# A change to a kernel

A Trainium2 kernel in Tile for eight cores. Each change is traced through the code before it is run; then its result is given, and at the end why.

## The inputs

From the reference program:

~~~python
D_MODEL = 1024
BATCH = 1
SEQ = 1024
DEPTH = 1
D_MIX = D_MODEL
RET_WIDTH = D_MIX // 2
RET_HEADS = 4
RET_HEAD_DIM = RET_WIDTH // RET_HEADS
RET_CHUNK = 128
ROPE_BASE = 10000.0
SSM_WIDTH = D_MIX - RET_WIDTH
SSM_GROUP = 16
SSM_GROUPS = SSM_WIDTH // SSM_GROUP
SSM_STATE = 64
DT_MIN = 1e-3
DT_MAX = 1e-1
D_FF = 4 * D_MODEL
NORM_EPS = 1e-6
IN_COLS = 4 * RET_WIDTH + SSM_WIDTH
kernel_name = "hymba_retnet_s5_sandwich_block"
_first_inputs = setup_float32
~~~

The reference program's inputs, by name, type and shape, before any split over the cores:

~~~text
x: bfloat16 [1, 1024, 1024]
norm_mix_pre: bfloat16 [1, 1024]
norm_mix_post: bfloat16 [1, 1024]
w_in: bfloat16 [1, 1024, 2560]
ret_gn_gain: bfloat16 [1, 512]
ssm_lambda_re: bfloat16 [1, 32, 64]
ssm_lambda_im: bfloat16 [1, 32, 64]
ssm_log_dt: bfloat16 [1, 32]
ssm_b_re: bfloat16 [1, 32, 64, 16]
ssm_b_im: bfloat16 [1, 32, 64, 16]
ssm_c_re: bfloat16 [1, 32, 16, 64]
ssm_c_im: bfloat16 [1, 32, 16, 64]
ssm_d: bfloat16 [1, 512]
w_glu: bfloat16 [1, 512, 1024]
w_out: bfloat16 [1, 1024, 1024]
norm_mlp_pre: bfloat16 [1, 1024]
norm_mlp_post: bfloat16 [1, 1024]
w_ff1: bfloat16 [1, 1024, 4096]
w_ff2: bfloat16 [1, 4096, 1024]
~~~

## The kernel

This version passes the check below. Parts that the changes do not touch are left out, as marked.

~~~python
import math
import ml_dtypes
import numpy as np
from concourse import bass, mybir
from concourse.masks import make_identity
from concourse.kernels.custom_comms.operand import DstId, remote_transfer
from concourse.libnrt import (
    TRN2_NUM_CORES_PER_NODE,
    PhysicalAddress,
    get_dma_mask_from_physical,
    logical_to_physical_core_id,
)
NODE = TRN2_NUM_CORES_PER_NODE
G8 = [list(range(8))]
BF = mybir.dt.bfloat16
F32 = mybir.dt.float32
ALU = mybir.AluOpType
ACTF = mybir.ActivationFunctionType
EPS = 1e-6
H = 4
NB = 64
NM = 9 + NB + 1
TWO_PI = 2.0 * math.pi
SIN_PI = 3.1415925
MAGIC = 12582912.0
QUAD = ("core_b", "hbm")
HP = ((0, 2), (2, 4), (4, 8))
GLUF = 2.0
# ... lines 29 to 63 left out
def _shared_constants():
    p = np.arange(128)
    mean4 = (p[:, None] % 32 == p[None, :] % 32) / 1024.0
    sel = p[:, None] % 32 == np.arange(32)[None, :]
    return np.concatenate([mean4, sel], axis=1).astype(np.float32)
def _arms(tc):
    for arm in tc.SwitchCoreId([mybir.EngineType.Pool], n=2 * NODE):
        rank = arm.logical % 8
        base = arm.logical - rank
        phys = [
            logical_to_physical_core_id(base + r, arm.node_id_4 & 1, trn_type="TRN2")
            for r in range(8)
        ]
        yield arm, rank, phys
def _masks(me, targets, per):
    taken, out = 0, []
    for t in targets:
        free = get_dma_mask_from_physical(me, t) & ~taken
        mine = [e for e in range(16) if free >> e & 1][:per]
        assert len(mine) == per
        m = sum(1 << e for e in mine)
        taken |= m
        out.append(m)
    return out
def _send(tcc, me, targets, per, sem, srcs, dsts):
    masks = _masks(me, targets, per)
    tr = []
    for t, m, s, d in zip(targets, masks, srcs, dsts):
        pa = PhysicalAddress.from_phys(t)
        tr.append(remote_transfer(dst_ids=[DstId(rid=pa.rid, pnc=pa.pnc)], dma_engine_mask=m,
                                  remote_sem=sem.sem, src=s, dst=d))
    tcc.remote_dma_fused(tr)
def kernel(tc, ins, outs):
    nc = tc.nc
    V, S, P, T = nc.vector, nc.scalar, nc.gpsimd, nc.tensor
# ... lines 99 to 104 left out
    with tc.sbuf_pool(name="main", bufs=1) as mp:
        pse = tc.psum_pool(name="ps", bufs=1)
        psp, nbank = pse.__enter__(), 4
        ep = tc.sbuf_pool(name="early", bufs=1)
        sb = ep.__enter__()
        def st(shape, dt, name):
            return sb.tile(shape, dt, name=name)
        def mt_(shape, dt, name):
            return mp.tile(shape, dt, name=name)
        def ps(shape, dt, name):
            return psp.tile(shape, dt, name=name, tag="bank", bufs=nbank)
        def bank4(name):
            return psp.tile([128, 4, 512], F32, name=name, tag="quad", bufs=1)
        def dep(dma, gate):
            tc.add_manual_dep(dma.ins, gate.ins.name, mybir.DependencyInfo(mybir.DependencyClass.Sync, mybir.DependencyReason.DATA))
# ... lines 120 to 130 left out
        S.activation(out=dum[:, 0:1], in_=zero1[:], func=ACTF.Exp)
# ... lines 132 to 134 left out
        S.dma_start(out=par[:, 0], in_=ins["ssm_lambda_re"][0].rearrange("(a b) p -> (b p) a", b=2))
        S.dma_start(out=par[:, 1], in_=ins["ssm_lambda_im"][0].rearrange("(a b) p -> (b p) a", b=2))
        pida = nc.scalar.partition_id()
        jqa = pida % 4
        identf = mt_([128, 128], F32, "identf")
        make_identity(nc, identf[:])
        identf = identf[:]
        ident = mt_([128, 128], BF, "ident")
        V.tensor_copy(out=ident[:], in_=identf)
# ... lines 144 to 148 left out
        wsrc = ins["w_in"][0].rearrange("(kt p) (b h c) -> p kt b h c", p=128, b=5, h=4)
        def wslice(b, jq):
            return wsrc[:, :, b, bass.ds(jq, 1), :].rearrange("p k h c -> p k (h c)")
        wu = st([128, 8, 128], BF, "wu")
        wkv = st([128, 2, 8, 128], BF, "wkv")
# ... lines 154 to 156 left out
        P.dma_start(out=gr[:, 0], in_=ins["norm_mix_pre"][0].rearrange("(k p) -> k p", p=128))
        P.dma_start(out=gr[:, 1], in_=ins["norm_mlp_pre"][0].rearrange("(k p) -> k p", p=128))
        mtt = st([128, NM], F32, "mtt")
        P.iota(mtt[:, 0:9], pattern=[[1, 9]], base=0, channel_multiplier=0, allow_small_or_imprecise_dtypes=True)
        mt = mtt[:]
        S.dma_start(out=mtt[:, 9:NM], in_=multc[bass.ds(pida // 4, 1)].rearrange("q p n -> (q p) n"))
        bri = st([128, 2, 4, 16], BF, "bri")
        P.dma_start(out=bri[:, 0], in_=ins["ssm_b_re"][0].rearrange("(a b) p c -> (b p) a c", b=2))
        P.dma_start(out=bri[:, 1], in_=ins["ssm_b_im"][0].rearrange("(a b) p c -> (b p) a c", b=2))
        cn = st([128, 2, 2, 64], BF, "cn")
        P.dma_start(out=cn[:, 0, 0], in_=ins["ssm_c_re"][0].rearrange("g c p -> (g c) p"))
        P.dma_start(out=cn[:, 1, 0], in_=ins["ssm_c_im"][0].rearrange("g c p -> (g c) p"))
# ... lines 169 to 171 left out
        cct = mt_([128, 140], F32, "cct")
# ... lines 173 to 175 left out
        wqg = st([128, 2, 8, 128], BF, "wqg")
# ... lines 177 to 182 left out
        wo = mt_([128, 8, 1024], BF, "wo")
        w1 = mt_([128, 8, 1024], BF, "w1")
        def rows(t, name, q):
            return nc.sync.dma_start(out=t[:, 2 * q:2 * q + 2], in_=ins[name][0, 256 * q:256 * q + 256].rearrange("(k p) c -> p k c", p=128))
        rows(wg, "w_glu", 0)
# ... lines 188 to 192 left out
        gpl = mt_([128, 256], BF, "gpl")
        gsrc = ins["norm_mlp_post"][0].rearrange("(b f) -> b f", b=4).unsqueeze(1).to_broadcast([4, 32, 256])
        nc.sync.dma_start(out=gpl[:], in_=gsrc)
        rows(wo, "w_out", 0)
        def warmup(n, wps=None):
            wps = ps([128, 512], F32, "wps")[:] if wps is None else wps
            for _ in range(n):
                T.matmul(wps, lhsT=ones[:], rhs=warm[:], start=True, stop=True)
        warmup(6)
        Bx = st([128, 2, 8, 128], BF, "Bx")
# ... lines 203 to 207 left out
        inb = mt_([128, 128], F32, "inb")
        P.memset(inb[:], 0.0)
        ins0 = mt_([128, 8], F32, "ins0")
        P.memset(ins0[:], 0.0)
        W = st([128, 2, 4, NB + 1], F32, "W")
        P.memset(W[:, :, :, 0], 0.0)
        mean4 = shct[:, 0:128]
        msg = st([128, 128], F32, "msg")
        msgs = st([128, 8], F32, "msgs")
        ym = mt_([128, 2, 4, 128], BF, "ym")
        hA = [mt_([128, 4, k1 - k0, 128], BF, "hA%d" % k0) for k0, k1 in HP]
        pr = mt_([128, 4, 4, 256], BF, "pr")
        fin = mt_([128, 4, 2, 4, 256], BF, "fin")
        x1l = mt_([128, 4, 256], BF, "x1l")
        e4l = mt_([128, 4], F32, "e4l")
        ccx = tc.collective(replica_groups=G8, sems=17,
                            shared_outs=[inb[:], ins0[:], ym[:], *[t[:] for t in hA], pr[:], fin[:], x1l[:], e4l[:]])
        cc = ccx.__enter__()
        s_mss, s_msr, s_yr, s_ys, s_x1, *s_rest = cc.sems
        s_h, s_part, s_fin = s_rest[:3], s_rest[3:8], s_rest[8:]
        gT_ps = ps([128, 2, 8], BF, "gT_ps")
        for q in range(2):
            T.transpose(out=gT_ps[:, q], in_=gr[:, q], identity=ident[0:8, 0:8])
        gT = mt_([128, 2, 8], F32, "gT")
        V.tensor_copy(out=gT[:], in_=gT_ps[:])
        xg = st([128, 8, 512], BF, "xg")
        def gain(k):
            if k not in (0, 2, 4):
                S.activation(out=xg[:, k], in_=xT[:, k], func=ACTF.Copy, scale=gT[:, 0, k:k + 1])
            else:
                V.tensor_scalar(out=xg[:, k], in0=xT[:, k], scalar1=gT[:, 0, k:k + 1], scalar2=None, op0=ALU.mult)
        dt = st([128, 4], F32, "dt")
        S.activation(out=dt[:], in_=par[:, 2], func=ACTF.Exp)
        gain(1)
        S.dma_start(out=wu[:], in_=wslice(4, jqa))
        gain(3)
        gain(0)
        pp = st([128, 16], F32, "pp")
        pa, pb, plr, pli = (pp[:, 4 * q:4 * q + 4] for q in range(4))
        V.tensor_scalar(out=plr, in0=par[:, 0], scalar1=-1e-4, scalar2=None, op0=ALU.min)
        V.tensor_copy(out=pli, in_=par[:, 1])
        V.tensor_tensor(out=pa, in0=plr, in1=dt[:], op=ALU.mult)
        V.scalar_tensor_tensor(out=pb, in0=pli, scalar=1.0 / TWO_PI, in1=dt[:], op0=ALU.mult, op1=ALU.mult)
        ea = st([128, 4, 9], F32, "ea")
        V.tensor_tensor(out=ea[:], in0=pa.unsqueeze(2).to_broadcast([128, 4, 9]), in1=mt[:, 0:9].unsqueeze(1).to_broadcast([128, 4, 9]), op=ALU.mult)
        S.activation(out=ea[:], in_=ea[:], func=ACTF.Exp)
        S.activation(out=dum[:, 1:2], in_=ea[:, 0, 0:1], func=ACTF.Sin)
        gram = bank4("gram")
        for kh in range(2):
            for n in range(4):
                for k in range(4 * kh, 4 * kh + 4):
                    xn = xT[:, k, 128 * n:128 * n + 128]
                    T.matmul(gram[:, n, 0:128], lhsT=xn, rhs=xn, start=(k == 0), stop=(k == 7))
            warmup(3)
        f = st([128, 4, 4], F32, "f")
        P.tensor_tensor(out=f[:, 0], in0=plr, in1=plr, op=ALU.mult)
        P.tensor_tensor(out=f[:, 1], in0=pli, in1=pli, op=ALU.mult)
        P.tensor_tensor(out=f[:, 0], in0=f[:, 0], in1=f[:, 1], op=ALU.add)
        D0 = st([128, 2, 4, NB + 1], F32, "D0")
        P.memset(D0[:], 0.0)
        def wrap_ops(t, k, act=False):
            turns = [
                lambda: S.activation(out=k, in_=t, func=ACTF.Copy, bias=MAGIC),
                lambda: S.activation(out=k, in_=k, func=ACTF.Copy, bias=-MAGIC),
            ] if act else [
                lambda: V.tensor_scalar(out=k, in0=t, scalar1=MAGIC, scalar2=MAGIC, op0=ALU.add, op1=ALU.subtract),
            ]
            return turns + [lambda: V.tensor_tensor(out=t, in0=t, in1=k, op=ALU.subtract)]
        def table_ops(m0, m1, name):
            n = m1 - m0
            th = st([128, 4, n], F32, "th" + name)
            thk = st([128, 4, n], F32, "thk" + name)
            sn = st([128, 4, n], F32, "sn" + name)
            cs = st([128, 4, n], F32, "cs" + name)
            ops = [lambda: (P if name == "b" else V).tensor_tensor(out=th[:], in0=pb.unsqueeze(2).to_broadcast([128, 4, n]),
                                                                   in1=mt[:, m0:m1].unsqueeze(1).to_broadcast([128, 4, n]), op=ALU.mult)]
            ops += wrap_ops(th[:], thk[:], act=(name == "b"))
            def sines():
                S.activation(out=cs[:], in_=th[:], func=ACTF.Sin, scale=SIN_PI)
                S.activation(out=sn[:], in_=th[:], func=ACTF.Sin, scale=2 * SIN_PI)
            def cos0():
                if name == "b":
                    S.activation(out=cs[:], in_=cs[:], func=ACTF.Square)
                else:
                    V.tensor_tensor(out=cs[:], in0=cs[:], in1=cs[:], op=ALU.mult)
            def cos1():
                V.tensor_scalar(out=cs[:], in0=cs[:], scalar1=-2.0, scalar2=1.0, op0=ALU.mult, op1=ALU.add)
# ... lines 295 to 298 left out
        csb, snb, opsb, sinesb, cosb0, cosb1 = table_ops(9, NM, "b")
# ... lines 300 to 302 left out
        V.reciprocal(out=f[:, 1], in_=f[:, 0])
        ops9[1]()
        ops9[2]()
        sines9()
        lp = st([128, 3, 4, 9], F32, "lp")
        P.tensor_tensor(out=f[:, 2], in0=plr, in1=f[:, 1], op=ALU.mult)
        P.tensor_tensor(out=f[:, 3], in0=pli, in1=f[:, 1], op=ALU.mult)
        ib = st([128, 4, 4, 16], F32, "ib")
        irb = f[:, 2].unsqueeze(2).to_broadcast([128, 4, 16])
        iib = f[:, 3].unsqueeze(2).to_broadcast([128, 4, 16])
        P.tensor_tensor(out=ib[:, 0], in0=bri[:, 0], in1=irb, op=ALU.mult)
        P.tensor_tensor(out=ib[:, 2], in0=bri[:, 1], in1=iib, op=ALU.mult)
        P.tensor_tensor(out=ib[:, 1], in0=bri[:, 1], in1=irb, op=ALU.mult)
        P.tensor_tensor(out=ib[:, 3], in0=bri[:, 0], in1=iib, op=ALU.mult)
        P.tensor_tensor(out=ib[:, 0], in0=ib[:, 0], in1=ib[:, 2], op=ALU.add)
        P.tensor_tensor(out=ib[:, 1], in0=ib[:, 1], in1=ib[:, 3], op=ALU.subtract)
        opsb[0]()
        for k in (2, 4, 5, 7, 6):
            gain(k)
        for ri in range(2):
            S.copy(out=cn[:, ri, 1], in_=cn[:, ri, 0])
        cos90()
        V.tensor_tensor(out=lp[:, 1], in0=ea[:], in1=sn9[:], op=ALU.mult)
        cos91()
        V.tensor_tensor(out=lp[:, 0], in0=ea[:], in1=cs9[:], op=ALU.mult)
        dk = st([128, 2, 4, 8], F32, "dk")
        V.tensor_tensor(out=dk[:], in0=lp[:, 0:2, :, 1:9], in1=lp[:, 0:2, :, 0:8], op=ALU.subtract)
        def kb(t, n, k0=0):
            return t[:, :, k0:k0 + n].rearrange("p g k -> p k g").unsqueeze(3).to_broadcast([128, n, 4, 16])
        def cb(t, n):
            return t.unsqueeze(1).to_broadcast([128, n, 4, 16])
        bt = st([128, 4, 8, 4, 16], F32, "bt")
        P.tensor_tensor(out=bt[:, 0], in0=kb(dk[:, 0], 8), in1=cb(ib[:, 0], 8), op=ALU.mult)
        ssn = st([128, 4], F32, "ssn")
        gj = st([128, 128], BF, "gj")
        rn = st([128, 4], F32, "rn")
        for n in range(4):
            V.tensor_tensor_reduce(out=gj[:], in0=gram[:, n, 0:128], in1=identf, scale=1.0 / 1024, scalar=EPS, op0=ALU.mult, op1=ALU.add,
                                   accum_out=ssn[:, n:n + 1])
        P.tensor_tensor(out=rn[:], in0=ssn[:], in1=nhalf[:], op=ALU.pow)
        opsb[1]()
        opsb[2]()
        S.copy(out=D0[:, :, :, 1:NB + 1], in_=ea[:, :, 8:9].unsqueeze(1).to_broadcast([128, 2, 4, NB]))
        V.tensor_tensor(out=bt[:, 1], in0=kb(dk[:, 1], 8), in1=cb(ib[:, 1], 8), op=ALU.mult)
        P.tensor_tensor(out=bt[:, 2], in0=kb(dk[:, 0], 8), in1=cb(ib[:, 1], 8), op=ALU.mult)
        V.tensor_tensor(out=bt[:, 3], in0=kb(dk[:, 1], 8), in1=cb(ib[:, 0], 8), op=ALU.mult)
# ... lines 349 to 354 left out
            V.tensor_tensor(out=Bv[sl, 0, :, :, h2, :], in0=bt[sl, 0], in1=bt[sl, 1], op=ALU.subtract)
        for h2 in range(2):
            (P if h2 else V).tensor_tensor(out=Bv[slice(64 * h2, 64 * h2 + 64), 1, :, :, h2, :], in0=bt[slice(64 * h2, 64 * h2 + 64), 2], in1=bt[slice(64 * h2, 64 * h2 + 64), 3], op=ALU.add)
        pu = [ps([128, 128], F32, "pu")[:] for _ in range(4)]
        un = st([128, 4, 128], BF, "un")
        for k in range(8):
            for n in range(4):
                T.matmul(pu[n], lhsT=xg[:, k, 128 * n:128 * n + 128], rhs=wu[:, k], start=(k == 0), stop=(k == 7))
        hs = [slice(64 * h2, 64 * h2 + 64) for h2 in range(2)]
        for n in range(4):
            S.activation(out=un[:, n], in_=pu[n], func=ACTF.Copy, scale=rn[:, n:n + 1])
        def proj(dst, w, ns):
            for n in ns:
                for k in range(8):
                    T.matmul(dst[:, n], lhsT=xg[:, k, 128 * n:128 * n + 128], rhs=w[:, k], start=(k == 0), stop=(k == 7))
        uT_ps = ps([128, 4, 128], BF, "uT_ps")
        for n in range(4):
            T.transpose(out=uT_ps[:, n], in_=un[:, n], identity=ident[:])
        uT = st([128, 512], BF, "uT")
        S.copy(out=uT[:], in_=uT_ps[:].rearrange("p a b -> p (a b)"))
        BT = st([128, 2, 8, 128], BF, "BT")
        pvq = bank4("pvq")
        u3 = uT[:].rearrange("p (n t) -> p n t", t=8)
        def bt_part(ri):
            bp = [ps([128, 4, 128], BF, "bp") for _ in range(2)]
            for k in range(8):
                T.transpose(out=bp[k // 4][:, k % 4], in_=Bx[:, ri, k], identity=ident[:])
            V.tensor_copy(out=BT[:, ri, 0:4], in_=bp[0][:])
            if ri:
                V.tensor_copy(out=BT[:, ri, 4:8], in_=bp[1][:])
            else:
                S.copy(out=BT[:, ri, 4:8], in_=bp[1][:])
        def pv_part(ri):
            for t in range(8):
                for g in range(4):
                    sl = slice(32 * g, 32 * g + 32)
                    T.matmul(pvq[:, g, NB * ri:NB * ri + NB], lhsT=BT[sl, ri, 7 - t], rhs=u3[sl, :, t], start=(t == 0), stop=(t == 7),
                             tile_position=(32 * g, 0))
        xkv = st([128, 4, 2, 64], BF, "xkv")
        vn = st([128, 4, 128], BF, "vn")
        vz = st([128, 4, 128], BF, "vz")
        kr = st([128, 4, 2, 64], BF, "kr")
        ta = st([128, 4, 2, 64], BF, "ta")
        tb_ = st([128, 4, 2, 64], BF, "tb_")
        def rotate(src, dst):
            V.tensor_tensor(out=ta[:], in0=src[:], in1=rope[:, :, 0:1].to_broadcast([128, 4, 2, 64]), op=ALU.mult)
            V.tensor_tensor(out=tb_[:], in0=src[:], in1=rope[:, :, 1:2].to_broadcast([128, 4, 2, 64]), op=ALU.mult)
            V.tensor_tensor(out=dst[:, :, 0], in0=ta[:, :, 0], in1=tb_[:, :, 1], op=ALU.subtract)
            V.tensor_tensor(out=dst[:, :, 1], in0=ta[:, :, 1], in1=tb_[:, :, 0], op=ALU.add)
        def flip(src, dst):
            fl = ps([128, 4, 128], BF, "fl")
            for n in range(4):
                T.transpose(out=fl[:, n], in_=src[:, n].rearrange("p a c -> p (a c)"), identity=ident[:])
            S.copy(out=dst[:], in_=fl[:])
        xq = st([128, 4, 2, 64], BF, "xq")
        qr = st([128, 4, 2, 64], BF, "qr")
        sg = st([128, 4, 128], BF, "sg")
        qT = st([128, 4, 128], BF, "qT")
        kT = st([128, 4, 128], BF, "kT")
        bt_part(0)
        ct_ps = ps([128, 2, 128], BF, "ct_ps")
        for ri in range(2):
            T.transpose(out=ct_ps[:, ri], in_=cn[:, ri].rearrange("p d s -> p (d s)"), identity=ident[:])
        opsb[3]()
        bt_part(1)
        sinesb()
        cosb0()
        cosb1()
        cst = st([128, 2, 4, 16], F32, "cst")
        for h2 in range(2):
            for ri in range(2):
                S.copy(out=cst[hs[h2], ri], in_=ct_ps[hs[h2], ri].rearrange("p (g b c) -> p g b c", g=4, b=2)[:, :, h2, :])
        for h2 in range(2):
            for ri in range(2):
                S.activation(out=Cx[hs[h2], ri, 0, :, 16 * h2:16 * h2 + 16], in_=cst[hs[h2], ri], func=ACTF.Copy, scale=1.0 - 2 * ri)
        rzz = st([128, 4], F32, "rzz")
        P.tensor_tensor(out=rz[:], in0=rn[:], in1=rn[:], op=ALU.mult)
        P.tensor_tensor(out=rzz[:], in0=rz[:], in1=cct[:, 128:132], op=ALU.mult)
        ctm = st([128, 4, 8, 4, 16], F32, "ctm")
        P.tensor_scalar(out=lp[:, 2], in0=lp[:, 1], scalar1=-1.0, scalar2=None, op0=ALU.mult)
        P.tensor_tensor(out=ctm[:, 0], in0=kb(lp[:, 0], 8, 1), in1=cb(cst[:, 0], 8), op=ALU.mult)
        P.tensor_tensor(out=ctm[:, 1], in0=kb(lp[:, 1], 8, 1), in1=cb(cst[:, 1], 8), op=ALU.mult)
        P.tensor_tensor(out=ctm[:, 2], in0=kb(lp[:, 2], 8, 1), in1=cb(cst[:, 0], 8), op=ALU.mult)
        P.tensor_tensor(out=ctm[:, 3], in0=kb(lp[:, 0], 8, 1), in1=cb(cst[:, 1], 8), op=ALU.mult)
        def cx_part(ri, h2):
            P.tensor_tensor(out=Cx[hs[h2], ri, 1:9, :, 16 * h2:16 * h2 + 16], in0=ctm[hs[h2], 2 * ri], in1=ctm[hs[h2], 2 * ri + 1], op=ALU.subtract)
        cx_part(0, 0)
        pk = ps([128, 4, 128], F32, "pk")
        pv_part(0)
        proj(pk, wkv[:, 0], (0,))
        pv_part(1)
        pv = pvq[:, :, 0:2 * NB].rearrange("p g (r n) -> p r g n", r=2)
        proj(pk, wkv[:, 0], (1, 2, 3))
        S.copy(out=xkv[:].rearrange("p n a c -> p n (a c)"), in_=pk[:])
        S.activation(out=dum[:, 0:1], in_=xkv[:, 0, 0, 0:1], func=ACTF.Gelu_apprx_tanh)
        m1 = sb.tile([128, 2, 4, NB], F32, name="m1", tag="A1")
        m2 = sb.tile([128, 2, 4, NB], F32, name="m2", tag="A2")
# ... lines 452 to 455 left out
        V.tensor_tensor(out=W[:, 0, :, 1:], in0=m1[:, 0], in1=m2[:, 1], op=ALU.add)
        V.tensor_tensor(out=W[:, 1, :, 1:], in0=m1[:, 1], in1=m2[:, 0], op=ALU.subtract)
        Z = st([128, 2, 4, NB + 1], F32, "Z")
        def scan():
            V.tensor_tensor_scan(out=Z[:].rearrange("p a b c -> p (a b c)"), data0=D0[:].rearrange("p a b c -> p (a b c)"),
                                 data1=W[:].rearrange("p a b c -> p (a b c)"), initial=0.0, op0=ALU.mult, op1=ALU.add)
        scan()
        V.tensor_copy(out=msgs[:].rearrange("p (a b) -> p a b", a=2), in_=Z[:, :, :, NB])
        for arm, rank, phys in _arms(tc):
            if rank < 4:
                _send(cc, phys[rank], [phys[rank + 4]], 8, s_mss, [msgs[:]], [ins0[:]])
            else:
                cc.wait_inc(s_mss, 8, acquire=[ins0[:]])
        for ri in range(2):
            for h2 in range(2):
# ... lines 471 to 474 left out
        S.copy(out=xq[:].rearrange("p n a c -> p n (a c)"), in_=pq[:])
# ... lines 476 to 481 left out
                             tile_position=(0, 32 * g))
        S.copy(out=Kb[:], in_=kp[:])
        pvv = ps([128, 4, 128], F32, "pvv")
        proj(pvv, wkv[:, 1], (0, 1, 2, 3))
        for n in range(4):
            S.activation(out=vz[:, n], in_=pvv[:, n], func=ACTF.Copy, scale=rzz[:, n:n + 1])
        rotate(xkv, kr)
        flip(kr, kT)
        rotate(xq, qr)
        flip(qr, qT)
        for n in range(4):
            S.activation(out=vn[:, n], in_=pvv[:, n], func=ACTF.Copy, scale=rz[:, n:n + 1])
        q2 = bank4("q2")
        pg = q2[:, 0].rearrange("p (n c) -> p n c", n=4)
        proj(pg, wqg[:, 1], (0,))
        sT_ps = ps([128, 4, 128], F32, "sT_ps")
        for n in range(4):
            T.matmul(sT_ps[:, n], lhsT=kT[:, n], rhs=qT[:, n], start=True, stop=True)
        sS = ps([128, 4, 128], F32, "sS")
        for n in range(4):
            for m in range(n + 1):
                T.matmul(sS[:, n], lhsT=kr[:, m].rearrange("p a c -> p (a c)"), rhs=vz[:, m], start=(m == 0), stop=(m == n))
        proj(pg, wqg[:, 1], (1,))
        V.scalar_tensor_tensor(out=Kb[:, 0], in0=shct[:, 128:160], scalar=dsk[:], in1=Kb[:, 0], op0=ALU.mult, op1=ALU.add)
        V.tensor_copy(out=W[:, :, :, 0], in_=ins0[:].rearrange("p (a b) -> p a b", a=2))
        scan()
        gate = V.tensor_copy(out=msg[:], in_=sS[:, 3])
        for arm, rank, phys in _arms(tc):
            if rank < 4:
                _send(cc, phys[rank], [phys[rank + 4]], 8, s_msr, [msg[:]], [inb[:]])
            else:
                cc.wait_inc(s_msr, 8, acquire=[inb[:]])
        for q in range(1, 4):
            d = rows(wo, "w_out", q)
            if q == 1:
                dep(d, gate)
        Rb = st([128, 3, 128], BF, "Rb")
        Ri = st([128, 4, 128], BF, "Ri")
        for n in range(3):
            S.activation(out=Rb[:, n], in_=sS[:, n], func=ACTF.Copy, scale=cct[:, 137 + n:138 + n])
        for n in range(4):
            S.activation(out=Ri[:, n], in_=inb[:], func=ACTF.Copy, scale=cct[:, 133 + n:134 + n])
        pY = ps([128, NB, 8], F32, "pY")
        for l in range(8):
            for g in range(4):
                sl = slice(32 * g, 32 * g + 32)
                T.matmul(pY[sl, :, l:8], lhsT=Kb[sl, l], rhs=u3[sl, :, 0:8 - l], start=(l == 0), stop=False, tile_position=(32 * g, 32 * g))
        sT = st([128, 4, 128], BF, "sT")
        d1 = sb.tile([128, 2, 4, NB], F32, name="d1", tag="A1")
        d2 = sb.tile([128, 2, 4, NB], F32, name="d2", tag="A2")
        sbt = st([128, 2, 4, NB], BF, "sbt")
        P.tensor_tensor(out=d2[:, 1], in0=snb[:, :, 0:NB], in1=Z[:, 1, :, 0:NB], op=ALU.mult)
        rh = st([128, 4], F32, "rh")
        rg = st([128, 4], F32, "rg")
        P.tensor_scalar(out=rh[:], in0=rn[:], scalar1=0.5, scalar2=None, op0=ALU.mult)
        P.tensor_tensor(out=rq[:], in0=rn[:], in1=cct[:, 132:133].to_broadcast([128, 4]), op=ALU.mult)
        P.tensor_tensor(out=rq2[:], in0=rq[:], in1=rq[:], op=ALU.mult)
        P.tensor_tensor(out=rg[:], in0=rq[:], in1=rh[:], op=ALU.mult)
        V.tensor_tensor(out=d1[:], in0=csb[:, :, 0:NB].unsqueeze(1).to_broadcast([128, 2, 4, NB]), in1=Z[:, :, :, 0:NB], op=ALU.mult)
        V.tensor_tensor(out=d2[:, 0], in0=snb[:, :, 0:NB], in1=Z[:, 0, :, 0:NB], op=ALU.mult)
        V.tensor_tensor(out=sT[:], in0=sT_ps[:], in1=cct[:, 0:128].unsqueeze(1).to_broadcast([128, 4, 128]), op=ALU.mult)
        V.tensor_tensor(out=sbt[:, 1], in0=d1[:, 1], in1=d2[:, 0], op=ALU.add)
        V.tensor_tensor(out=sbt[:, 0], in0=d1[:, 0], in1=d2[:, 1], op=ALU.subtract)
        for t in range(8):
            for ri in range(2):
                for g in range(4):
                    T.matmul(pY[32 * g:32 * g + 32, :, t], lhsT=Cx[:, ri, t + 1, g], rhs=sbt[:, ri, g], start=False,
                             stop=(t == 7 and ri == 1), tile_position=(0, 32 * g))
        proj(pg, wqg[:, 1], (2,))
        yp = ps([128, 4, 128], F32, "yp")
        for n in range(4):
            T.matmul(yp[:, n], lhsT=sT[:, n], rhs=vn[:, n], start=True, stop=False)
            if n:
                T.matmul(yp[:, n], lhsT=qT[:, n], rhs=Rb[:, n - 1], start=False, stop=False)
            T.matmul(yp[:, n], lhsT=qT[:, n], rhs=Ri[:, n], start=False, stop=True)
        proj(pg, wqg[:, 1], (3,))
        ysT = st([128, 4, 128], BF, "ysT")
        gate = S.activation(out=ysT[:].rearrange("p a b -> p (a b)"), in_=pY[:].rearrange("p n t -> p (n t)"), func=ACTF.Gelu_apprx_tanh)
        th_ = st([128, 4, 128], BF, "th_")
        for n in range(4):
            S.activation(out=th_[:, n], in_=pg[:, n], func=ACTF.Tanh, scale=rh[:, n:n + 1])
        for q in range(2):
            d = rows(w1, "w_ff1", q)
            if q == 0:
                dep(d, gate)
        for arm, rank, phys in _arms(tc):
            q, j = rank // 4, rank % 4
            _send(cc, phys[rank], phys[4 * q:4 * q + 4], 4, s_ys, [ysT[:, t] for t in range(4)], [ym[:, 1, j]] * 4)
        cc.wait_inc(s_ys, 16, acquire=[ym[:, 1]])
        bst = st([128, 4, 6], F32, "bst")
        mv = st([128, 4, 2], F32, "mv")
# ... lines 573 to 577 left out
        V.tensor_tensor(out=gs_[:], in0=mv[:, :, 1], in1=rq2[:], op=ALU.mult)
        V.tensor_scalar(out=gs_[:], in0=gs_[:], scalar1=EPS, scalar2=None, op0=ALU.add)
        P.tensor_tensor(out=gs_[:], in0=gs_[:], in1=nhalf[:], op=ALU.pow)
        V.scalar_tensor_tensor(out=sg[:], in0=th_[:], scalar=1.0, in1=pg[:], op0=ALU.add, op1=ALU.mult)
        V.tensor_tensor(out=sg[:], in0=sg[:], in1=gng[:].unsqueeze(1).to_broadcast([128, 4, 128]), op=ALU.mult)
        yn = st([128, 4, 128], BF, "yn")
        dg = st([128, 4, 128], BF, "dg")
        yrT_ps = q2[:, 1].rearrange("p (n c) -> p n c", n=4)
        for n in range(4):
            V.scalar_tensor_tensor(out=yn[:, n], in0=yp[:, n], scalar=mv[:, n, 0:1], in1=sg[:, n], op0=ALU.subtract, op1=ALU.mult)
        for n in range(4):
            V.tensor_scalar(out=dg[:, n], in0=ident[:], scalar1=gs_[:, n:n + 1], scalar2=rg[:, n:n + 1], op0=ALU.mult, op1=ALU.mult)
        yrT = st([128, 4, 128], BF, "yrT")
        warmup(6, q2[:, 2])
        pb_ = ps([128, 4, 128], F32, "pb_")
        tb = st([128, 4, 128], F32, "tb")
        pa_ = ps([128, 4, 128], F32, "pa_")
# ... lines 595 to 604 left out
        for n in range(4):
            T.matmul(yrT_ps[:, n], lhsT=yn[:, n], rhs=dg[:, n], start=True, stop=True)
        gate = S.activation(out=yrT[:], in_=yrT_ps[:], func=ACTF.Copy, scale=GLUF)
        for q in range(2, 4):
            d = rows(w1, "w_ff1", q)
            if q == 2:
                dep(d, gate)
        for arm, rank, phys in _arms(tc):
            q, j = rank // 4, rank % 4
            _send(cc, phys[rank], phys[4 * q:4 * q + 4], 4, s_yr, [yrT[:, t] for t in range(4)], [ym[:, 0, j]] * 4)
        cc.wait_inc(s_yr, 16, acquire=[ym[:, 0]])
        ep.__exit__(None, None, None)
        pse.__exit__(None, None, None)
        psl = tc.psum_pool(name="psl", bufs=1, reuse_waits="tile")
        psp, nbank = psl.__enter__(), 8
        lpool = tc.sbuf_pool(name="late", bufs=1, reuse_waits="tile")
        sb = lpool.__enter__()
        w2 = st([128, 8, 1024], BF, "w2")
# ... lines 623 to 634 left out
        S.activation(out=junk[:, 0], in_=mx[0][:], func=ACTF.Square, scale=1.0 / 32, accum_out=ss[:, 0:1])
        for h2 in range(2):
            S.activation(out=junk[:, 1, 0:256], in_=mx[1 + h2][:], func=ACTF.Square, scale=1.0 / 32, accum_out=ss[:, 1 + h2:2 + h2])
        V.scalar_tensor_tensor(out=ss[:, 0:1], in0=ss[:, 0:1], scalar=EPS * GLUF ** 2, in1=ss[:, 1:2], op0=ALU.add, op1=ALU.add)
        V.tensor_tensor(out=rm[:], in0=ss[:, 2:3], in1=ss[:, 0:1], op=ALU.add)
        P.tensor_tensor(out=rm[:], in0=rm[:], in1=nhalf[:, 0:1], op=ALU.pow)
# ... lines 641 to 645 left out
        def x1_part(h2):
            sl = slice(256 * h2, 256 * h2 + 256)
            V.scalar_tensor_tensor(out=mb[:, 0, sl], in0=mx[0][:, sl], scalar=rm[:], in1=gpost[:, sl], op0=ALU.mult, op1=ALU.mult)
            V.tensor_tensor(out=x1[:, sl], in0=mb[:, 0, sl], in1=xo[:, sl], op=ALU.add)
        def h_piece(pc):
# ... lines 651 to 660 left out
            for arm, rank, phys in _arms(tc):
                q, j = rank // 4, rank % 4
                _send(cc, phys[rank], phys[4 * q:4 * q + 4], 4, s_h[pc], [hT[:, k0:k1]] * 4, [hA[pc][:, j]] * 4)
            cc.wait_inc(s_h[pc], 16, acquire=[hA[pc][:]])
        x1_part(0)
        V.tensor_tensor(out=mb[:, 1], in0=mb[:, 1], in1=gpost[:, 512:1024], op=ALU.mult)
# ... lines 667 to 669 left out
        V.tensor_tensor(out=x1[:, 512:1024], in0=mb[:, 1], in1=xo[:, 512:1024], op=ALU.add)
# ... lines 671 to 697 left out
        for pc, (k0, k1) in enumerate(HP):
            for ft in range(8):
# ... lines 700 to 703 left out
                if k1 == 8:
                    rl = sb.tile([128, 512], F32, name="rl", tag="rl", bufs=3)
# ... lines 706 to 724 left out
        def exchange(t, hh):
            bs = (2 * hh, 2 * hh + 1)
            for arm, rank, phys in _arms(tc):
                q, j = rank // 4, rank % 4
                _send(cc, phys[rank], [phys[4 * q + r] for r in range(4) for _ in bs], 2, s_part[t],
                      [part[32 * r:32 * r + 32, t, 256 * b:256 * b + 256] for r in range(4) for b in bs],
                      [pr[32 * b:32 * b + 32, t, j] for _ in range(4) for b in bs])
            if hh:
                cc.wait_inc(s_part[t], 32, acquire=[pr[:, t]])
        fst = {}
        def total(t):
            s2 = sb.tile([128, 2], F32, name="s2", tag="s2", bufs=2)
            om = sb.tile([128, 256], F32, name="om", tag="om", bufs=2)
# ... lines 738 to 741 left out
            else:
                sq = sb.tile([128, 2, 256], F32, name="sq", tag="sq", bufs=2)
                sm = sb.tile([128, 256], F32, name="sm_", tag="sm_", bufs=2)
# ... lines 745 to 749 left out
        def scale(t):
            s2, om = fst[t]
            ms = ps([128, 1], F32, "ms")
            T.matmul(ms[:], lhsT=mean4, rhs=s2[:, 0:1], start=True, stop=True)
            V.tensor_tensor(out=s2[:, 1:2], in0=ms[:], in1=e4l[:, t:t + 1], op=ALU.add)
            P.tensor_tensor(out=s2[:, 1:2], in0=s2[:, 1:2], in1=nhalf[:, 0:1], op=ALU.pow)
        def finish(t):
            s2, om = fst[t]
            V.scalar_tensor_tensor(out=fo[:, t], in0=om[:], scalar=s2[:, 1:2], in1=x1l[:, t], op0=ALU.mult, op1=ALU.add)
        def deliver(t):
            for arm, rank, phys in _arms(tc):
                q, j = rank // 4, rank % 4
                if rank:
                    _send(cc, phys[rank], [phys[0]] * 4, 2, s_fin[t], [fo[32 * b:32 * b + 32, t] for b in range(4)],
                          [fin[32 * j:32 * j + 32, t, q, b] for b in range(4)])
            for b in range(4):
                if b % 2:
                    S.copy(out=fin[0:32, t, 0, b], in_=fo[32 * b:32 * b + 32, t])
                else:
                    V.tensor_copy(out=fin[0:32, t, 0, b], in_=fo[32 * b:32 * b + 32, t])
        def at6(t):
            def at(ft):
                if ft == 6:
                    scale(t)
            return at
# ... lines 775 to 805 left out
~~~

## The check

Each version is built for the chip and then run in the instruction-level simulator with its race detector on. The run must end, and the outputs must be finite and agree with the reference within bounds. A version can fail by a data race, a semaphore race, a deadlock, NaN or inf, wrong values, a read of memory that it has not written, or a refusal by the build. The simulator fills memory that was never written with NaN and refuses most reads of bytes that still belong to an earlier tile. Tile gives a tile its slot at its first write; tiles of one tag take their slots in the order in which the code first writes them, while other ready work may be reordered; a deadlock over slots is found when the kernel is built. The race detector takes semaphore waits and drains, with what follows from them, as order. Queue order serves between TensorE's matmuls and transposes, except in the row-tile case below; on another engine it does not order a compute instruction's write after an earlier compute instruction's read, whatever the distance. It also counts as data races, when nothing orders them, two engines on one PSUM bank and 32-partition quadrant, reads included; two matmuls from different row tiles of one tiling mode into one bank and quadrant; and two Pool instructions in which different Q7 cores both read or both write the same 16 partitions, the cores being counted from each operand's start partition. A wait on an engine's compute instruction covers its earlier compute instructions. Most reads of SBUF or PSUM bytes last written under another tensor's name are refused, padding included.

## Change 1, to the kernel above

~~~diff
--- before.py
+++ after.py
@@ -193,7 +193,6 @@
         gpl = mt_([128, 256], BF, "gpl")
         gsrc = ins["norm_mlp_post"][0].rearrange("(b f) -> b f", b=4).unsqueeze(1).to_broadcast([4, 32, 256])
         nc.sync.dma_start(out=gpl[:], in_=gsrc)
-        rows(wo, "w_out", 0)
         def warmup(n, wps=None):
             wps = ps([128, 512], F32, "wps")[:] if wps is None else wps
             for _ in range(n):
@@ -220,11 +219,6 @@
         fin = mt_([128, 4, 2, 4, 256], BF, "fin")
         x1l = mt_([128, 4, 256], BF, "x1l")
         e4l = mt_([128, 4], F32, "e4l")
-        ccx = tc.collective(replica_groups=G8, sems=17,
-                            shared_outs=[inb[:], ins0[:], ym[:], *[t[:] for t in hA], pr[:], fin[:], x1l[:], e4l[:]])
-        cc = ccx.__enter__()
-        s_mss, s_msr, s_yr, s_ys, s_x1, *s_rest = cc.sems
-        s_h, s_part, s_fin = s_rest[:3], s_rest[3:8], s_rest[8:]
         gT_ps = ps([128, 2, 8], BF, "gT_ps")
         for q in range(2):
             T.transpose(out=gT_ps[:, q], in_=gr[:, q], identity=ident[0:8, 0:8])
@@ -238,9 +232,8 @@
                 V.tensor_scalar(out=xg[:, k], in0=xT[:, k], scalar1=gT[:, 0, k:k + 1], scalar2=None, op0=ALU.mult)
         dt = st([128, 4], F32, "dt")
         S.activation(out=dt[:], in_=par[:, 2], func=ACTF.Exp)
+        S.dma_start(out=wu[:], in_=wslice(4, jqa))
         gain(1)
-        S.dma_start(out=wu[:], in_=wslice(4, jqa))
-        gain(3)
         gain(0)
         pp = st([128, 16], F32, "pp")
         pa, pb, plr, pli = (pp[:, 4 * q:4 * q + 4] for q in range(4))
@@ -252,13 +245,14 @@
         V.tensor_tensor(out=ea[:], in0=pa.unsqueeze(2).to_broadcast([128, 4, 9]), in1=mt[:, 0:9].unsqueeze(1).to_broadcast([128, 4, 9]), op=ALU.mult)
         S.activation(out=ea[:], in_=ea[:], func=ACTF.Exp)
         S.activation(out=dum[:, 1:2], in_=ea[:, 0, 0:1], func=ACTF.Sin)
-        gram = bank4("gram")
+        gram = [ps([128, 128], F32, "gram")[:] for _ in range(4)]
+        puq = bank4("puq")
         for kh in range(2):
             for n in range(4):
                 for k in range(4 * kh, 4 * kh + 4):
                     xn = xT[:, k, 128 * n:128 * n + 128]
-                    T.matmul(gram[:, n, 0:128], lhsT=xn, rhs=xn, start=(k == 0), stop=(k == 7))
-            warmup(3)
+                    T.matmul(gram[n], lhsT=xn, rhs=xn, start=(k == 0), stop=(k == 7))
+            warmup(3, puq[:, 0])
         f = st([128, 4, 4], F32, "f")
         P.tensor_tensor(out=f[:, 0], in0=plr, in1=plr, op=ALU.mult)
         P.tensor_tensor(out=f[:, 1], in0=pli, in1=pli, op=ALU.mult)
@@ -279,9 +273,14 @@
             thk = st([128, 4, n], F32, "thk" + name)
             sn = st([128, 4, n], F32, "sn" + name)
             cs = st([128, 4, n], F32, "cs" + name)
-            ops = [lambda: (P if name == "b" else V).tensor_tensor(out=th[:], in0=pb.unsqueeze(2).to_broadcast([128, 4, n]),
-                                                                   in1=mt[:, m0:m1].unsqueeze(1).to_broadcast([128, 4, n]), op=ALU.mult)]
-            ops += wrap_ops(th[:], thk[:], act=(name == "b"))
+            def angles():
+                if name == "b":
+                    for g in range(4):
+                        S.activation(out=th[:, g], in_=mt[:, m0:m1], func=ACTF.Copy, scale=pb[:, g:g + 1])
+                else:
+                    V.tensor_tensor(out=th[:], in0=pb.unsqueeze(2).to_broadcast([128, 4, n]),
+                                    in1=mt[:, m0:m1].unsqueeze(1).to_broadcast([128, 4, n]), op=ALU.mult)
+            ops = [angles] + wrap_ops(th[:], thk[:])
             def sines():
                 S.activation(out=cs[:], in_=th[:], func=ACTF.Sin, scale=SIN_PI)
                 S.activation(out=sn[:], in_=th[:], func=ACTF.Sin, scale=2 * SIN_PI)
@@ -304,6 +303,7 @@
         ops9[1]()
         ops9[2]()
         sines9()
+        gain(3)
         lp = st([128, 3, 4, 9], F32, "lp")
         P.tensor_tensor(out=f[:, 2], in0=plr, in1=f[:, 1], op=ALU.mult)
         P.tensor_tensor(out=f[:, 3], in0=pli, in1=f[:, 1], op=ALU.mult)
@@ -316,7 +316,6 @@
         P.tensor_tensor(out=ib[:, 3], in0=bri[:, 0], in1=iib, op=ALU.mult)
         P.tensor_tensor(out=ib[:, 0], in0=ib[:, 0], in1=ib[:, 2], op=ALU.add)
         P.tensor_tensor(out=ib[:, 1], in0=ib[:, 1], in1=ib[:, 3], op=ALU.subtract)
-        opsb[0]()
         for k in (2, 4, 5, 7, 6):
             gain(k)
         for ri in range(2):
@@ -337,12 +336,10 @@
         gj = st([128, 128], BF, "gj")
         rn = st([128, 4], F32, "rn")
         for n in range(4):
-            V.tensor_tensor_reduce(out=gj[:], in0=gram[:, n, 0:128], in1=identf, scale=1.0 / 1024, scalar=EPS, op0=ALU.mult, op1=ALU.add,
+            V.tensor_tensor_reduce(out=gj[:], in0=gram[n], in1=identf, scale=1.0 / 1024, scalar=EPS, op0=ALU.mult, op1=ALU.add,
                                    accum_out=ssn[:, n:n + 1])
         P.tensor_tensor(out=rn[:], in0=ssn[:], in1=nhalf[:], op=ALU.pow)
-        opsb[1]()
-        opsb[2]()
-        S.copy(out=D0[:, :, :, 1:NB + 1], in_=ea[:, :, 8:9].unsqueeze(1).to_broadcast([128, 2, 4, NB]))
+        opsb[0]()
         V.tensor_tensor(out=bt[:, 1], in0=kb(dk[:, 1], 8), in1=cb(ib[:, 1], 8), op=ALU.mult)
         P.tensor_tensor(out=bt[:, 2], in0=kb(dk[:, 0], 8), in1=cb(ib[:, 1], 8), op=ALU.mult)
         V.tensor_tensor(out=bt[:, 3], in0=kb(dk[:, 1], 8), in1=cb(ib[:, 0], 8), op=ALU.mult)
@@ -355,7 +352,12 @@
             V.tensor_tensor(out=Bv[sl, 0, :, :, h2, :], in0=bt[sl, 0], in1=bt[sl, 1], op=ALU.subtract)
         for h2 in range(2):
             (P if h2 else V).tensor_tensor(out=Bv[slice(64 * h2, 64 * h2 + 64), 1, :, :, h2, :], in0=bt[slice(64 * h2, 64 * h2 + 64), 2], in1=bt[slice(64 * h2, 64 * h2 + 64), 3], op=ALU.add)
-        pu = [ps([128, 128], F32, "pu")[:] for _ in range(4)]
+        ccx = tc.collective(replica_groups=G8, sems=17,
+                            shared_outs=[inb[:], ins0[:], ym[:], *[t[:] for t in hA], pr[:], fin[:], x1l[:], e4l[:]])
+        cc = ccx.__enter__()
+        s_mss, s_msr, s_yr, s_ys, s_x1, *s_rest = cc.sems
+        s_h, s_part, s_fin = s_rest[:3], s_rest[3:8], s_rest[8:]
+        pu = [puq[:, n, 0:128] for n in range(4)]
         un = st([128, 4, 128], BF, "un")
         for k in range(8):
             for n in range(4):
@@ -367,23 +369,9 @@
             for n in ns:
                 for k in range(8):
                     T.matmul(dst[:, n], lhsT=xg[:, k, 128 * n:128 * n + 128], rhs=w[:, k], start=(k == 0), stop=(k == 7))
-        uT_ps = ps([128, 4, 128], BF, "uT_ps")
-        for n in range(4):
-            T.transpose(out=uT_ps[:, n], in_=un[:, n], identity=ident[:])
+        BT = st([128, 2, 8, 128], BF, "BT")
         uT = st([128, 512], BF, "uT")
-        S.copy(out=uT[:], in_=uT_ps[:].rearrange("p a b -> p (a b)"))
-        BT = st([128, 2, 8, 128], BF, "BT")
-        pvq = bank4("pvq")
         u3 = uT[:].rearrange("p (n t) -> p n t", t=8)
-        def bt_part(ri):
-            bp = [ps([128, 4, 128], BF, "bp") for _ in range(2)]
-            for k in range(8):
-                T.transpose(out=bp[k // 4][:, k % 4], in_=Bx[:, ri, k], identity=ident[:])
-            V.tensor_copy(out=BT[:, ri, 0:4], in_=bp[0][:])
-            if ri:
-                V.tensor_copy(out=BT[:, ri, 4:8], in_=bp[1][:])
-            else:
-                S.copy(out=BT[:, ri, 4:8], in_=bp[1][:])
         def pv_part(ri):
             for t in range(8):
                 for g in range(4):
@@ -411,19 +399,32 @@
         sg = st([128, 4, 128], BF, "sg")
         qT = st([128, 4, 128], BF, "qT")
         kT = st([128, 4, 128], BF, "kT")
-        bt_part(0)
         ct_ps = ps([128, 2, 128], BF, "ct_ps")
         for ri in range(2):
             T.transpose(out=ct_ps[:, ri], in_=cn[:, ri].rearrange("p d s -> p (d s)"), identity=ident[:])
-        opsb[3]()
-        bt_part(1)
-        sinesb()
-        cosb0()
-        cosb1()
         cst = st([128, 2, 4, 16], F32, "cst")
         for h2 in range(2):
             for ri in range(2):
                 S.copy(out=cst[hs[h2], ri], in_=ct_ps[hs[h2], ri].rearrange("p (g b c) -> p g b c", g=4, b=2)[:, :, h2, :])
+        pk = ps([128, 4, 128], F32, "pk")
+        proj(pk, wkv[:, 0], (0, 1))
+        uT_ps = ps([128, 4, 128], BF, "uT_ps")
+        bp = [ps([128, 8, 128], BF, "bp") for _ in range(2)]
+        for k in range(8):
+            T.transpose(out=bp[0][:, k], in_=Bx[:, 0, k], identity=ident[:])
+        for n in range(4):
+            T.transpose(out=uT_ps[:, n], in_=un[:, n], identity=ident[:])
+        S.copy(out=uT[:], in_=uT_ps[:].rearrange("p a b -> p (a b)"))
+        for k in range(8):
+            T.transpose(out=bp[1][:, k], in_=Bx[:, 1, k], identity=ident[:])
+        opsb[1]()
+        opsb[2]()
+        V.tensor_copy(out=BT[:, 0], in_=bp[0][:])
+        S.copy(out=BT[:, 1], in_=bp[1][:])
+        sinesb()
+        cosb0()
+        cosb1()
+        S.copy(out=D0[:, :, :, 1:NB + 1], in_=ea[:, :, 8:9].unsqueeze(1).to_broadcast([128, 2, 4, NB]))
         for h2 in range(2):
             for ri in range(2):
                 S.activation(out=Cx[hs[h2], ri, 0, :, 16 * h2:16 * h2 + 16], in_=cst[hs[h2], ri], func=ACTF.Copy, scale=1.0 - 2 * ri)
@@ -439,12 +440,11 @@
         def cx_part(ri, h2):
             P.tensor_tensor(out=Cx[hs[h2], ri, 1:9, :, 16 * h2:16 * h2 + 16], in0=ctm[hs[h2], 2 * ri], in1=ctm[hs[h2], 2 * ri + 1], op=ALU.subtract)
         cx_part(0, 0)
-        pk = ps([128, 4, 128], F32, "pk")
+        pvq = bank4("pvq")
         pv_part(0)
-        proj(pk, wkv[:, 0], (0,))
         pv_part(1)
         pv = pvq[:, :, 0:2 * NB].rearrange("p g (r n) -> p r g n", r=2)
-        proj(pk, wkv[:, 0], (1, 2, 3))
+        proj(pk, wkv[:, 0], (2, 3))
         S.copy(out=xkv[:].rearrange("p n a c -> p n (a c)"), in_=pk[:])
         S.activation(out=dum[:, 0:1], in_=xkv[:, 0, 0, 0:1], func=ACTF.Gelu_apprx_tanh)
         m1 = sb.tile([128, 2, 4, NB], F32, name="m1", tag="A1")
@@ -482,55 +482,56 @@
                              tile_position=(0, 32 * g))
         S.copy(out=Kb[:], in_=kp[:])
         pvv = ps([128, 4, 128], F32, "pvv")
-        proj(pvv, wkv[:, 1], (0, 1, 2, 3))
-        for n in range(4):
-            S.activation(out=vz[:, n], in_=pvv[:, n], func=ACTF.Copy, scale=rzz[:, n:n + 1])
+        proj(pvv, wkv[:, 1], (0, 1, 2))
         rotate(xkv, kr)
         flip(kr, kT)
+        proj(pvv, wkv[:, 1], (3,))
+        for n in range(4):
+            S.activation(out=vz[:, n], in_=pvv[:, n], func=ACTF.Copy, scale=rzz[:, n:n + 1])
         rotate(xq, qr)
         flip(qr, qT)
         for n in range(4):
             S.activation(out=vn[:, n], in_=pvv[:, n], func=ACTF.Copy, scale=rz[:, n:n + 1])
-        q2 = bank4("q2")
-        pg = q2[:, 0].rearrange("p (n c) -> p n c", n=4)
-        proj(pg, wqg[:, 1], (0,))
-        sT_ps = ps([128, 4, 128], F32, "sT_ps")
-        for n in range(4):
-            T.matmul(sT_ps[:, n], lhsT=kT[:, n], rhs=qT[:, n], start=True, stop=True)
+        pse.__exit__(None, None, None)
+        psl = tc.psum_pool(name="psl", bufs=1, reuse_waits="tile")
+        psp, nbank = psl.__enter__(), 8
+        for _ in range(4):
+            ps([128, 512], F32, "skip")
         sS = ps([128, 4, 128], F32, "sS")
         for n in range(4):
             for m in range(n + 1):
                 T.matmul(sS[:, n], lhsT=kr[:, m].rearrange("p a c -> p (a c)"), rhs=vz[:, m], start=(m == 0), stop=(m == n))
-        proj(pg, wqg[:, 1], (1,))
+        sT_ps = ps([128, 4, 128], F32, "sT_ps")
+        for n in range(4):
+            T.matmul(sT_ps[:, n], lhsT=kT[:, n], rhs=qT[:, n], start=True, stop=True)
         V.scalar_tensor_tensor(out=Kb[:, 0], in0=shct[:, 128:160], scalar=dsk[:], in1=Kb[:, 0], op0=ALU.mult, op1=ALU.add)
-        V.tensor_copy(out=W[:, :, :, 0], in_=ins0[:].rearrange("p (a b) -> p a b", a=2))
+        gate = V.tensor_copy(out=W[:, :, :, 0], in_=ins0[:].rearrange("p (a b) -> p a b", a=2))
+        for q in (0, 2, 3):
+            d = rows(wo, "w_out", q)
+            if q == 0:
+                dep(d, gate)
         scan()
-        gate = V.tensor_copy(out=msg[:], in_=sS[:, 3])
+        S.copy(out=msg[:], in_=sS[:, 3])
+        d1 = sb.tile([128, 2, 4, NB], F32, name="d1", tag="A1")
+        d2 = sb.tile([128, 2, 4, NB], F32, name="d2", tag="A2")
+        sbt = st([128, 2, 4, NB], BF, "sbt")
+        P.tensor_tensor(out=d2[:, 1], in0=snb[:, :, 0:NB], in1=Z[:, 1, :, 0:NB], op=ALU.mult)
         for arm, rank, phys in _arms(tc):
             if rank < 4:
                 _send(cc, phys[rank], [phys[rank + 4]], 8, s_msr, [msg[:]], [inb[:]])
             else:
                 cc.wait_inc(s_msr, 8, acquire=[inb[:]])
-        for q in range(1, 4):
-            d = rows(wo, "w_out", q)
-            if q == 1:
-                dep(d, gate)
         Rb = st([128, 3, 128], BF, "Rb")
         Ri = st([128, 4, 128], BF, "Ri")
         for n in range(3):
             S.activation(out=Rb[:, n], in_=sS[:, n], func=ACTF.Copy, scale=cct[:, 137 + n:138 + n])
-        for n in range(4):
-            S.activation(out=Ri[:, n], in_=inb[:], func=ACTF.Copy, scale=cct[:, 133 + n:134 + n])
         pY = ps([128, NB, 8], F32, "pY")
         for l in range(8):
             for g in range(4):
                 sl = slice(32 * g, 32 * g + 32)
                 T.matmul(pY[sl, :, l:8], lhsT=Kb[sl, l], rhs=u3[sl, :, 0:8 - l], start=(l == 0), stop=False, tile_position=(32 * g, 32 * g))
-        sT = st([128, 4, 128], BF, "sT")
-        d1 = sb.tile([128, 2, 4, NB], F32, name="d1", tag="A1")
-        d2 = sb.tile([128, 2, 4, NB], F32, name="d2", tag="A2")
-        sbt = st([128, 2, 4, NB], BF, "sbt")
-        P.tensor_tensor(out=d2[:, 1], in0=snb[:, :, 0:NB], in1=Z[:, 1, :, 0:NB], op=ALU.mult)
+        pg = ps([128, 4, 128], F32, "pg")
+        proj(pg, wqg[:, 1], (0, 1))
         rh = st([128, 4], F32, "rh")
         rg = st([128, 4], F32, "rg")
         P.tensor_scalar(out=rh[:], in0=rn[:], scalar1=0.5, scalar2=None, op0=ALU.mult)
@@ -539,31 +540,32 @@
         P.tensor_tensor(out=rg[:], in0=rq[:], in1=rh[:], op=ALU.mult)
         V.tensor_tensor(out=d1[:], in0=csb[:, :, 0:NB].unsqueeze(1).to_broadcast([128, 2, 4, NB]), in1=Z[:, :, :, 0:NB], op=ALU.mult)
         V.tensor_tensor(out=d2[:, 0], in0=snb[:, :, 0:NB], in1=Z[:, 0, :, 0:NB], op=ALU.mult)
-        V.tensor_tensor(out=sT[:], in0=sT_ps[:], in1=cct[:, 0:128].unsqueeze(1).to_broadcast([128, 4, 128]), op=ALU.mult)
         V.tensor_tensor(out=sbt[:, 1], in0=d1[:, 1], in1=d2[:, 0], op=ALU.add)
         V.tensor_tensor(out=sbt[:, 0], in0=d1[:, 0], in1=d2[:, 1], op=ALU.subtract)
+        sT = st([128, 4, 128], BF, "sT")
+        V.tensor_tensor(out=sT[:], in0=sT_ps[:], in1=cct[:, 0:128].unsqueeze(1).to_broadcast([128, 4, 128]), op=ALU.mult)
         for t in range(8):
             for ri in range(2):
                 for g in range(4):
                     T.matmul(pY[32 * g:32 * g + 32, :, t], lhsT=Cx[:, ri, t + 1, g], rhs=sbt[:, ri, g], start=False,
                              stop=(t == 7 and ri == 1), tile_position=(0, 32 * g))
-        proj(pg, wqg[:, 1], (2,))
+        proj(pg, wqg[:, 1], (2, 3))
+        ysT = st([128, 4, 128], BF, "ysT")
+        gate = S.activation(out=ysT[:].rearrange("p a b -> p (a b)"), in_=pY[:].rearrange("p n t -> p (n t)"), func=ACTF.Gelu_apprx_tanh)
+        for n in range(4):
+            S.activation(out=Ri[:, n], in_=inb[:], func=ACTF.Copy, scale=cct[:, 133 + n:134 + n])
         yp = ps([128, 4, 128], F32, "yp")
         for n in range(4):
             T.matmul(yp[:, n], lhsT=sT[:, n], rhs=vn[:, n], start=True, stop=False)
             if n:
                 T.matmul(yp[:, n], lhsT=qT[:, n], rhs=Rb[:, n - 1], start=False, stop=False)
             T.matmul(yp[:, n], lhsT=qT[:, n], rhs=Ri[:, n], start=False, stop=True)
-        proj(pg, wqg[:, 1], (3,))
-        ysT = st([128, 4, 128], BF, "ysT")
-        gate = S.activation(out=ysT[:].rearrange("p a b -> p (a b)"), in_=pY[:].rearrange("p n t -> p (n t)"), func=ACTF.Gelu_apprx_tanh)
         th_ = st([128, 4, 128], BF, "th_")
         for n in range(4):
             S.activation(out=th_[:, n], in_=pg[:, n], func=ACTF.Tanh, scale=rh[:, n:n + 1])
-        for q in range(2):
-            d = rows(w1, "w_ff1", q)
-            if q == 0:
-                dep(d, gate)
+        d = rows(wo, "w_out", 1)
+        dep(d, gate)
+        rows(w1, "w_ff1", 0)
         for arm, rank, phys in _arms(tc):
             q, j = rank // 4, rank % 4
             _send(cc, phys[rank], phys[4 * q:4 * q + 4], 4, s_ys, [ysT[:, t] for t in range(4)], [ym[:, 1, j]] * 4)
@@ -582,13 +584,13 @@
         V.tensor_tensor(out=sg[:], in0=sg[:], in1=gng[:].unsqueeze(1).to_broadcast([128, 4, 128]), op=ALU.mult)
         yn = st([128, 4, 128], BF, "yn")
         dg = st([128, 4, 128], BF, "dg")
-        yrT_ps = q2[:, 1].rearrange("p (n c) -> p n c", n=4)
+        yrT_ps = ps([128, 4, 128], F32, "yrT_ps")
         for n in range(4):
             V.scalar_tensor_tensor(out=yn[:, n], in0=yp[:, n], scalar=mv[:, n, 0:1], in1=sg[:, n], op0=ALU.subtract, op1=ALU.mult)
         for n in range(4):
             V.tensor_scalar(out=dg[:, n], in0=ident[:], scalar1=gs_[:, n:n + 1], scalar2=rg[:, n:n + 1], op0=ALU.mult, op1=ALU.mult)
         yrT = st([128, 4, 128], BF, "yrT")
-        warmup(6, q2[:, 2])
+        warmup(6)
         pb_ = ps([128, 4, 128], F32, "pb_")
         tb = st([128, 4, 128], F32, "tb")
         pa_ = ps([128, 4, 128], F32, "pa_")
@@ -605,18 +607,15 @@
         for n in range(4):
             T.matmul(yrT_ps[:, n], lhsT=yn[:, n], rhs=dg[:, n], start=True, stop=True)
         gate = S.activation(out=yrT[:], in_=yrT_ps[:], func=ACTF.Copy, scale=GLUF)
-        for q in range(2, 4):
+        for q in range(1, 4):
             d = rows(w1, "w_ff1", q)
-            if q == 2:
+            if q == 1:
                 dep(d, gate)
         for arm, rank, phys in _arms(tc):
             q, j = rank // 4, rank % 4
             _send(cc, phys[rank], phys[4 * q:4 * q + 4], 4, s_yr, [yrT[:, t] for t in range(4)], [ym[:, 0, j]] * 4)
         cc.wait_inc(s_yr, 16, acquire=[ym[:, 0]])
         ep.__exit__(None, None, None)
-        pse.__exit__(None, None, None)
-        psl = tc.psum_pool(name="psl", bufs=1, reuse_waits="tile")
-        psp, nbank = psl.__enter__(), 8
         lpool = tc.sbuf_pool(name="late", bufs=1, reuse_waits="tile")
         sb = lpool.__enter__()
         w2 = st([128, 8, 1024], BF, "w2")
~~~

### Trace

1. The diff in order.
 - `rows(wo, "w_out", 0)` leaves the start; the collective entry moves from before `gT_ps` to after the `Bv` writes.
 - The `wu` DMA moves above `gain(1)`; `gain(3)` moves below `sines9()`.
 - `gram` becomes four "bank" tiles; the "quad" tile becomes `puq`, taking three warmups, then `pu`.
 - Table "b" angles become four ScalarE copies scaled by `pb[:, g:g + 1]`; wrapping goes to VectorE. `opsb` is called later, and so is the `D0` copy.
 - `bt_part` goes; `bp` becomes two [128, 8, 128] BF tiles. `ct_ps`, `pk`, `uT_ps` are reordered; `pvq` is made later.
 - `proj(pvv, ..)` splits 3 + 1 around `flip(kr, kT)`.
 - `pse` exits and `psl` (8 banks) opens before `sS`, with four "skip" tiles; `q2` becomes `pg` and `yrT_ps`.
 - `msg` is copied by ScalarE; `d2[:, 1]` moves before the `s_msr` arms; `Ri` moves after `ysT`; `wo` and `w1` row loads are re-gated.

2. Do early PSUM slots suffice? "bank" has 4, "quad" 4 banks, together all 8. First writes run `wps`, `gT_ps`, `gram[0]`..`gram[3]`. `gram[0]` and `gram[1]` can take the free two; the others reuse `wps` (never read) and `gT_ps` (freed by the `gT` copy). All four then stay until `tensor_tensor_reduce`. No printed "bank" tile is written in between, since both warmups name `puq[:, 0]`.

3. Next come `ct_ps`, `pk`, `bp[0]`, `uT_ps`: four slots. `bp[1]` is the fifth. `ct_ps` is freed by the four `cst` copies, which precede the `uT` copy on ScalarE and need only its transposes. No cycle. `pk` lives until the `xkv` copy; later `pvv` plus `fl` fit beside `pq` and `kp`. This stays within four.

4. Accumulation. `gram[n]` runs k 0-3 at kh=0, then 4-7 at kh=1, with other groups and a warmup between. Each is in its own bank, so a start at `gram[1]` cannot clear bits of `gram[0]`; the Trainium skill's page on PSUM says a first matmul clears a whole bank on its quadrants. Likewise `pu[n] = puq[:, n, 0:128]` interleaves n inside k, with one bank per n. The warmup's 512 columns in bank 0 precede `pu[0]`'s start on the TensorE queue, and that start overwrites columns 0-127, the only ones read. `pk`, `pvv` and `pg` share a bank among four n, but each n finishes k=7 before the next starts, even across the split calls.

5. `pvq` takes the quad after the `un` reads of `puq`. In `pv_part`, bank g receives only row tile 32g, for both ri, so no two row tiles meet in one bank. Removing the `proj` between the parts changes nothing there.

6. `bp` is 8 × 128 × 2 = 2048 bytes, exactly one bank. Each transpose writes 128 contiguous 2-byte elements starting at multiples of 256 bytes: aligned pairs. `BT[:, 0]` and `BT[:, 1]` match [128, 8, 128], so all of `BT` is written before `pv_part`.

7. Is the `opsb` index range right? `wrap_ops` without act returns two entries, so `[angles]` plus two gives indices 0, 1, 2. Calls are 0, 1, 2, and `opsb[3]()` is gone. The angle copy writes `th[:, g]` [128, 65] from `mt[:, 9:74]`, with a [128, 1] scale; that is the same product as before. The two-step MAGIC rounding is the form table "9" already runs. `sinesb` follows `opsb[2]`. Part of `table_ops` is left out; its return is unchanged.

8. `D0` columns 1..64 are now copied after `cosb1()`. Column 0 comes from the memset, and the first reader is `scan()`, still later. `ea[:, :, 8:9]` is not rewritten in printed lines. This closes.

9. Does a late collective entry expose the shared outputs? Both memsets of `inb` and `ins0` still precede it, and the first printed user of `cc` is the `s_mss` send after `scan()`. The semaphores are unpacked there too. A peer's remote write comes only after its entry; no local write to a shared tile is left between the entry and the first send. Semaphore counts are unchanged: 8, 8, 16, 16.

10. Early closing of `pse`. Every early tile is last used before it: `pvv` by `vn`, `fl` by `qT`, `pvq` by `m1`/`m2`, `kp` by `Kb`. Closures `ps` and `warmup` read `psp` and `nbank` at call time, so they get the new pool. `reuse_waits="tile"` covers old readers. The exit now precedes `ep.__exit__`, so the two are no longer nested; one pool is PSUM and the other SBUF, and no printed line shows a rule linking them. The Trainium skill does not say.

11. The "skip" tiles are never written, so by first-write slotting they hold no bank and cannot block. First writes in `psl`: `sS`, `sT_ps`, `pY`, `pg`, `yp`, `wps`, then `pb_`, `pa_`, `yrT_ps` in some order. The ninth needs a freed slot; `sS` ends at `Rb`/`msg` and `sT_ps` at `sT`, both before. Every column read of `sS`, `pg`, `yp` and `yrT_ps` is written under its own name; `pY` is covered by l=0. No printed use of `q2` survives.

12. `pg` is read by ScalarE (`th_`) and VectorE (`sg`), and `sS` only by ScalarE. The PSUM page warns that reads by two engines in one bank collide. `sg` takes `th_` as input, so it follows all four tanh reads.

13. Pool order: `d2[:, 1]` now comes before the `s_msr` arms. It needs the second `Z`, hence `ins0`. Ranks 0-3 keep their zeros; ranks 4-7 wait on `s_mss`, whose senders need only the first scan. Ranks 0-3 then send `msg`. No ring of waits.

14. Could `d2` race with `cx_part(.., 1)`, whose operands start at partition 64? Different tiles: `Cx`/`ctm` against `snb`/`Z`/`d2`. In code order, the `cx_part` calls stand before the second `scan()`, and `d2` waits on that scan; Tile likely orders the two Pool instructions, but no printed line shows by what wait. Lines 471-481 are partly left out.

15. `d1`/`d2` reuse tags A1/A2 after `m1`/`m2` are consumed by the `W` adds, which precede the scans. `Ri` still follows `wait_inc(s_msr, 8, acquire=[inb[:]])` and precedes `yp`.

16. Weights: `wo` gets 0, 2, 3, then 1; `w1` gets 0, then 1, 2, 3. All eight row blocks are written, each before the consumers in code order. The gates are earlier VectorE/ScalarE instructions that need no `wo`, so no cycle.

17. Forecast: no printed line leads to a fault. The riskiest new access is the `sS` write into banks just given up by `pse`; `reuse_waits="tile"` closes it. Residual doubt lies in the pool exit order and the unwritten "skip" tiles, both builder matters.

Verdict before the run: it passes the check (chance of passing: 81 in 100).

### Result

The version passed the check.

## Why change 1 passed

A near version read memory that it had not written, or went out of bounds:

~~~text
concourse.bass_interp.WorkerFailure: Worker process crashed during simulation: 1 (exit code 1), 2 (exit code 1), 6 (exit code 1)
Worker 1 raised RuntimeError: Attempt to read data for sbuf tensor Ri_1269 (id: 99) accessed memory that's uninitialized
(The other workers' errors are in this exception's `raised`, and on stderr.)
~~~

From that version to this one:

~~~diff
--- before.py
+++ after.py
@@ -550,5 +550,9 @@
                     T.matmul(pY[32 * g:32 * g + 32, :, t], lhsT=Cx[:, ri, t + 1, g], rhs=sbt[:, ri, g], start=False,
                              stop=(t == 7 and ri == 1), tile_position=(0, 32 * g))
-        proj(pg, wqg[:, 1], (2,))
+        proj(pg, wqg[:, 1], (2, 3))
+        ysT = st([128, 4, 128], BF, "ysT")
+        gate = S.activation(out=ysT[:].rearrange("p a b -> p (a b)"), in_=pY[:].rearrange("p n t -> p (n t)"), func=ACTF.Gelu_apprx_tanh)
+        for n in range(4):
+            S.activation(out=Ri[:, n], in_=inb[:], func=ACTF.Copy, scale=cct[:, 133 + n:134 + n])
         yp = ps([128, 4, 128], F32, "yp")
         for n in range(4):
@@ -557,9 +561,4 @@
                 T.matmul(yp[:, n], lhsT=qT[:, n], rhs=Rb[:, n - 1], start=False, stop=False)
             T.matmul(yp[:, n], lhsT=qT[:, n], rhs=Ri[:, n], start=False, stop=True)
-        proj(pg, wqg[:, 1], (3,))
-        ysT = st([128, 4, 128], BF, "ysT")
-        gate = S.activation(out=ysT[:].rearrange("p a b -> p (a b)"), in_=pY[:].rearrange("p n t -> p (n t)"), func=ACTF.Gelu_apprx_tanh)
-        for n in range(4):
-            S.activation(out=Ri[:, n], in_=inb[:], func=ACTF.Copy, scale=cct[:, 133 + n:134 + n])
         th_ = st([128, 4, 128], BF, "th_")
         for n in range(4):
~~~

The place where the near version broke is `Ri`. The change takes its four copies from beside `Rb` and puts them after the `ysT` activation. They still stand before the matmul `T.matmul(yp[:, n], lhsT=qT[:, n], rhs=Ri[:, n], ...)`. Tile tracks dependencies in the order the code traces them, so a reader placed before the writer has nothing to wait for.

The near version had `ysT` and the four `S.activation(out=Ri[:, n], in_=inb[:], ...)` after the `yp` loop. Nothing had written `Ri` when the matmuls read it, and the message says so: "Attempt to read data for sbuf tensor Ri_1269 ... uninitialized". It names the tensor and not the reader; the only printed reader of `Ri` is the `yp` matmul. Workers 1, 2 and 6 crashed; only worker 1's error is printed.

In this version `proj(pg, wqg[:, 1], (2, 3))`, `ysT` and the `Ri` copies all precede `yp`, so each `Ri[:, n]` is written before it is read. The copies also read `inb` after `cc.wait_inc(s_msr, 8, acquire=[inb[:]])`; that call only declares the count, but later reads of `inb` wait for it. On ranks below 4 `inb` keeps its memset zeros. A chip run: not run.

The trace in hindsight. The forecast was right. Step 15 decided it: `Ri` follows the `acquire=[inb[:]]` line and "precedes `yp`"; it gave this half a sentence, and step 17 named the `sS` write as the riskiest access instead.

Step 1 is false in "taking three warmups": `warmup(3, puq[:, 0])` stands in the `kh` loop, so it is two calls and six matmuls.

The pass settles the doubts that step 17 keeps from steps 10 and 11: the build accepted `pse` closing before `ep`, and the unwritten "skip" tiles caused no failure. Step 9's statement about a peer's entry was a guess. Steps 7, 11 and 14 leaned partly on left-out lines.

To carry over. When a change delays a tile's only writes, as with the copies into `Ri`, find the first reader in code order and check that every slice it reads is written above it.
